# A change to a kernel

A Trainium2 kernel in raw Bass. Each change is traced through the code before it is run; then its result is given, and at the end why.

## The inputs

From the reference program:

~~~python
D_MODEL = 1024
BATCH = 1
SEQ = 256
DEPTH = 2
N_MIXERS = 2
N_REC_LAYERS = (DEPTH + 1) // 2
N_ATT_LAYERS = DEPTH // 2
EPS = 1e-6
D_RNN = D_MODEL
RG_BLOCKS = 4
RG_BW = D_RNN // RG_BLOCKS
CONV_W = 4
RG_C = 8.0
H_ATT = 16
D_QK = 64
D_V = 64
D_LAT = 128
H_IDX = 8
D_IDX = 64
TOPK_MAX = 256
Q_BLOCK = 128
ATT_SCALE = D_QK ** -0.5
IDX_W_SCALE = (H_IDX ** -0.5) * (D_IDX ** -0.5)
ATT_IN_SPLITS = [H_ATT * D_QK,
                 H_ATT * D_QK + D_LAT,
                 H_ATT * D_QK + D_LAT + H_IDX * D_IDX,
                 H_ATT * D_QK + D_LAT + H_IDX * D_IDX + D_IDX]
ATT_IN_DIM = ATT_IN_SPLITS[-1] + H_IDX
NUM_BUCKETS = 32
MAX_DISTANCE = 128
MAX_EXACT = NUM_BUCKETS // 2
D_FF = 4 * D_MODEL
DEPTH_2 = 1
GRID_W = 64
CTX_LEN = 256
D_BRANCH = D_MODEL // 2
NA_HEAD_DIM = 64
NA_HEADS = D_BRANCH // NA_HEAD_DIM
WIN_ROWS = 8
WIN_COLS = 16
Q_COLS = 16
BAND_COLS = min(Q_COLS + WIN_COLS, GRID_W)
SHORT_CONV_W = 3
CONF_CONV_W = 31
N_BRANCH = 3
NEG_INF = -1e30
def setup_inputs(seed=0):
    out = dict(first_inputs(seed))
    for name, value in second_inputs(seed + 1).items():
        if name != "x":
            out[name + "_2"] = value
    return out
def setup_inputs(seed=0):
    import zlib
    import numpy as np
    out = dict(_drawn_inputs(seed))
    spreads = {}
    factors = {'rec_b_a': 8.0,
     'rec_b_x': 8.0,
     'att_kv_norm_g': 7.488,
     'ctx_2': 2.742,
     'q_norm_g_2': 8.0,
     'k_norm_g_2': 8.0,
     'rpb_2': 52.912,
     'conv_conf_b_2': 8.0,
     'ln_conf_g_2': 5.851,
     'ln_conf_b_2': 25.811}
    for name, (base, spread) in spreads.items():
        noise = np.random.default_rng([zlib.crc32(name.encode()), seed]).standard_normal(out[name].shape)
        drawn = base * np.exp(spread * noise) if base else spread * noise
        out[name] = __import__('jax').numpy.asarray(drawn.astype(out[name].dtype))
    for name, factor in factors.items():
        out[name] = (out[name] * factor).astype(out[name].dtype)
    return out
~~~

## The kernel

This version passes the check below. Parts that the changes do not touch are left out, as marked.

~~~python
from contextlib import ExitStack
import numpy as np
import concourse.bass as bass
from concourse import mybir
F32 = mybir.dt.float32
F32R = mybir.dt.float32r
ACT = mybir.ActivationFunctionType
ALU = mybir.AluOpType
P = 128
S = 256
D = 1024
DT = D // P
FF = 4 * D
FT = FF // P
# ... lines 15 to 20 left out
H_IDX, D_IDX = 8, 64
# ... lines 22 to 27 left out
DB = 512
BT = DB // P
H2 = 8
GRID_W, ROWS, WIN_COLS = 64, S // 64, 16
RPB_R, RPB_C = 15, 31
CC_W = 31
SC_W = 3
MASKED = -1e30
TAKEN = -3e38
UNIT = 2048
# ... lines 38 to 44 stand in the diff
_u = 0
for _n, _c in STAGES:
    U0[_n] = _u
    _u += _c
UNITS = _u
NUNITS = dict(STAGES)
PLAIN = [("xr_first", 2), ("w_ax0", 1), ("w_ax1", 1), ("rec_out", 4)]
N0 = {}
_u = 0
for _n, _c in PLAIN:
    N0[_n] = 2 * _u
    _u += _c
# ... lines 57 to 63 stand in the diff
for _n, _c in FILLS:
    F0[_n] = _u
    _u += _c
G0 = {"cg": 0, "za": 2, "cz": 4, "bz": 6, "gates": 8}
COLS = [("g_mix0", 8), ("g_mlp0", 8), ("g_mix1", 8), ("g_mlp1", 8), ("g_final", 8), ("conv_w", 32), ("conv_b", 8),
        ("b_a", 8), ("b_x", 8), ("lam", 8), ("kv_g", 1), ("g2", 8), ("b_ada", 24), ("q_g", 1), ("k_g", 1),
        ("short_w", 12), ("conf_w", 124), ("conf_b", 4), ("ln_g", 4), ("ln_b", 4)]
C0 = {}
# ... lines 72 to 105 left out
def build(nc, w, plain_w, ada_w, x_in, ctx_in, cond_in, cols_in, wi_in, relb_in, rpb_in, c_ident, c_caus, c_oh, c_grp, c_grpT, c_col,
          rel_scratch, out):
    with ExitStack() as ctx:
        def sb(name, shape, dt=F32, scope=ctx):
            return scope.enter_context(nc.sbuf_tensor(name, shape, dt))
        def sem(name):
            return ctx.enter_context(nc.semaphore(name))
# ... lines 113 to 121 left out
        eps = sb("eps", [P, 1])
        rt = sb("rt", [P, S])
        R = sb("R", [P, 2, S])
        rctx = sb("rctx", [P, S])
# ... lines 126 to 130 left out
        ada_prod = sb("ada_prod", [P, D])
        qg8 = sb("qg8", [P, 1])
# ... lines 133 to 135 left out
        h5_sq, h5_acc, h5_rt, h5_r = (ada_prod[:, i * S:(i + 1) * S] for i in range(4))
        with ExitStack() as room:
            ada_raw = sb("ada_raw", [P, 2, D], F32, room)
            cond = sb("cond", [P, 2, D], F32, room)
        hch = sb("hch", [P, DT, S], F32R)
        hcl = sb("hcl", [P, DT, S], F32R)
        with ExitStack() as room5:
            with ExitStack() as room:
                q2 = sb("q2", [P, BT, S], F32, room)
                kk = sb("kk", [P, BT, 2 * S], F32, room)
                bl = sb("bl", [P, 2, 2, 2 * S], F32, room)
# ... lines 147 to 153 stand in the diff
            nm2 = sb("nm2", [P, 2], F32, room5)
# ... lines 155 to 161 stand in the diff
            bc = sb("bc", [P, BT, S], F32, room5)
            cvp = sb("cvp", [P, BT, S + 2], F32, room5)
            bz = sb("bz", [P, BT, S], F32, room5)
            ca = sb("ca", [P, BT, S], F32, room5)
            cg = sb("cg", [P, BT, S], F32, room5)
# ... lines 167 to 173 stand in the diff
            xr = sb("xr", [P, DT, S + CONV_W - 1], F32, room)
            xc = sb("xc", [P, DT, S], F32, room)
            plain = sb("plain", [P, NR, CH], F32, room)
            gate = sb("gate", [P, DT, S], F32, room)
            ra = sb("ra", [P, DT, S], F32, room)
            iu = sb("iu", [P, DT, S], F32, room)
            tv = sb("tv", [P, DT, S], F32, room)
            a2 = sb("a2", [P, DT, S], F32, room)
# ... lines 182 to 194 left out
        with ExitStack() as room:
# ... lines 196 to 198 left out
            V = sb("V", [P, QB, D], F32, room)
# ... lines 200 to 208 left out
            caus = sb("caus", [P, P + S], F32, room)
# ... lines 210 to 219 left out
        bank = [ctx.enter_context(nc.psum_tensor(f"bank{i}", [P, 512], F32)) for i in range(8)]
        LOGIT = (bank[4], bank[5])
        PAIR = ((bank[4], bank[5]), (bank[2], bank[3]))
        TURN = bank[6]
        OUTB = bank[7]
        names = """xg_ready plain_used cols_loaded consts_loaded rel_loaded w_hi_ready w_lo_ready chunk_used bank_emptied
# ... lines 226 to 231 left out
            ctx_modulated ctx_hi ctx_lo h5_squares h5_sum h5_root h5_ready h5_hi h5_lo consts5_loaded qk_squared qk_sums
            qk_root qk_rstd qk_spread qk_normed logits2_full logits2_read exp2_ready probs2_ready probs2_turned
# ... lines 234 to 236 left out
        S_ = {n: sem(n) for n in names}
# ... lines 238 to 242 left out
        def col(name, i=0, n=1):
            return cols[:, C0[name] + i:C0[name] + i + n]
        def wide(ap, n=2):
            return ap.unsqueeze(1).to_broadcast([P, n, S])
        def two(b):
            return b[:, :].rearrange("p (a n) -> p a n", a=2)
# ... lines 249 to 297 left out
        def _(pool):
# ... lines 299 to 301 left out
            G.memset(eps[:], EPS).then_inc(S_["ones_ready"], 1)
# ... lines 303 to 394 left out
            pool.dma_start(caus[:], c_caus).then_inc(S_["caus_loaded"], 16)
            pool.wait_ge(S_["bank_emptied"], F0["lat"] + 1)
            G.tensor_tensor(csq[:], ci[:, 0], ci[:, 0], ALU.mult).then_inc(S_["c_square"], 1)
            squares_by_pair(x, 4, lambda j: pool.wait_ge(S_["bank_emptied"], F0["att_out"] + j + 1))
            mlp_squares("1")
            def scale_ctx(m):
                if m == 0:
                    pool.wait_ge(S_["rstd_ready"], 3)
                G.tensor_tensor(cx[:, m], cx[:, m], rctx[:], ALU.mult).then_inc(S_["ctx_scaled"], 1)
            squares_by_tile(5, F0["down1"], scale_ctx)
            pool.wait_ge(S_["ctx_modulated"], DT)
            pool.wait_ge(S_["ctx_lo"], DT)
            for dst, src in ((colm[:], c_col), (grp[:], c_grp), (grpT[:], c_grpT)):
                pool.dma_start(dst, src).then_inc(S_["consts5_loaded"], 16)
# ... lines 409 to 428 left out
            for i, (src, name) in enumerate(((kk[:, :, S:2 * S], "ck"), (kk[:, :, 0:S], "k"), (q2[:], "q2"))):
                pool.wait_ge(S_["bank_emptied"], F0[name] + 2)
                G.tensor_tensor(qsq[i][:], src, src, ALU.mult).then_inc(S_["qk_squared"], 1)
            pool.wait_ge(S_["consts5_loaded"], 48)
# ... lines 433 to 439 left out
            pool.wait_ge(S_["short_conv"], BT)
            G.tensor_tensor(bb[:], bb[:], bc[:], ALU.mult).then_inc(S_["yb_ready"], 1)
            pool.wait_ge(S_["outs2_copied"], NG2 // 2)
            G.tensor_tensor(oT[:], oT[:], za[:], ALU.mult).then_inc(S_["ya_ready"], 1)
            pool.wait_ge(S_["conf_centred"], 1)
            G.tensor_tensor(ca[:], cu[:], cu[:], ALU.mult).then_inc(S_["conf_squared"], 1)
        @block.tensor
        def _(pe):
            mmul = nc.tensor.matmul
# ... lines 449 to 458 left out
            def gemm(u0, n, f0, rhs, parity=None, banks=(0, 1), s="bank_emptied", first_wait=None, free=None):
                def unit(q, r):
# ... lines 461 to 466 left out
                    for c in range(2):
                        chunk_ready(q, r, c)
                        for k in range(DT):
                            if first_wait is not None and c == 0 and isinstance(q, int) and q * 4 + r == u0:
                                first_wait(k)
                            mm = acc3(b[:, c * S:(c + 1) * S], (2 * r + c) % 4, k * P, *rhs(k), k == 0, k == DT - 1)
                        mm.then_inc(S_["chunk_used"], 1)
                quads(pe, u0, u0 + n, unit)
            def stage(name, rhs, skip=0, n=None, **kw):
                n = NUNITS[name] - skip if n is None else n
                gemm(U0[name] + skip, n, F0[name] + skip, rhs, **kw)
            def xs(k):
# ... lines 479 to 481 left out
            def square_sum(k):
# ... lines 483 to 486 left out
                mmul(TURN[:, 0:S], ones[:], acc[:, 1], start=False, stop=True).then_inc(S_["sum_in_psum"], 1)
            def plain_gemm(name, unit, f, rhs, first_wait=None):
# ... lines 489 to 491 left out
                for c in range(2):
                    n = N0[name] + 2 * unit + c
                    pe.wait_ge(s_plain[n % NR], 16 * (n // NR + 1))
                    for k in range(DT):
                        if first_wait is not None and c == 0:
                            first_wait(k)
                        mm = mmul(b[:, c * S:(c + 1) * S], plain[:, n % NR, k * P:(k + 1) * P], rhs(k),
                                  start=k == 0, stop=k == DT - 1)
                    mm.then_inc(S_["plain_used"], 1)
            def block_gates(h):
                for i in range(2):
                    n = N0[f"w_ax{h}"] + i
                    pe.wait_ge(s_plain[n % NR], 16 * (n // NR + 1))
                    for e in range(2):
# ... lines 506 to 510 left out
                        for m in range(2):
                            for k in range(2):
                                w0 = (e * 4 + m * 2 + k) * P
                                mm = mmul(bank[2 + b][:, m * S:(m + 1) * S], plain[:, n % NR, w0:w0 + P],
                                          xc[:, 2 * blk + k], start=k == 0, stop=k == 1)
                    mm.then_inc(S_["plain_used"], 1)
# ... lines 517 to 521 left out
            mmul(bank[4][0:H1, 0:RLEN], relb[:], reloh[:], start=True, stop=True).then_inc(S_["rel_psum"], 1)
            gemm(U0["xr"], 1, F0["xr"] + 2, xs, first_wait=lambda k: pe.wait_ge(S_["x_lo_ready"], k + 1))
# ... lines 524 to 532 left out
            def mlp(name, i, ks):
                base = (8, 24)[i]
                stage("up" + name, xs, n=1, first_wait=lambda k: pe.wait_ge(S_["x_lo_ready"], base + k + 1))
# ... lines 536 to 538 left out
                def unit(q, r):
                    half = (r - u0) % 2
# ... lines 541 to 544 left out
                    for c in range(2):
                        chunk_ready(q, r, c)
                        for k in range(8):
# ... lines 548 to 550 left out
                            mm = acc3(b[:, 0:S], (2 * r + c) % 4, k * P, hhi[:, kt], hlo[:, kt], kt == 0, kt == FT - 1)
                        mm.then_inc(S_["chunk_used"], 1)
# ... lines 553 to 559 left out
            stage("lat", xs, n=1, first_wait=lambda k: pe.wait_ge(S_["x_lo_ready"], 16 + k + 1))
# ... lines 561 to 563 left out
            for k in range(DT):
                mmul(OUTB[0:2 * H_IDX, 0:S], wihl[:, k], xh[:, k], start=k == 0, stop=False)
                mm = mmul(OUTB[0:2 * H_IDX, 0:S], wihl[:, k], xl[:, k], start=False, stop=k == DT - 1)
            mm.then_inc(S_["wi_psum"], 1)
            pe.wait_ge(S_["c_square"], 1)
            pe.wait_ge(S_["root_ready"], 4)
            mmul(TURN[:, 0:S], ones[:], csq[:], start=True, stop=True).then_inc(S_["c_sum"], 1)
            def dots(g):
# ... lines 572 to 575 left out
                for i in range(2):
                    mm = mmul(LOGIT[g % 2][:, i * nk:(i + 1) * nk], ci[lo:lo + 64, 1 + 2 * j + i, b * P:(b + 1) * P],
                              ci[lo:lo + 64, 5, 0:nk], start=True, stop=True)
                mm.then_inc(S_["dots_full"], 1)
            pe.wait_ge(S_["bank_emptied"], F0["lat"] + 3)
            for j in range(4):
                dots(2 * j)
                if j == 0:
                    pe.wait_ge(S_["wi_rows"], 1)
                    pe.wait_ge(S_["consts_loaded"], 16)
                    for b in range(QB):
                        for i in range(2):
                            mm = mmul(OUTB[:, S + b * H_IDX:S + (b + 1) * H_IDX], wit[:, b * P:(b + 1) * P],
                                      ident[0:2 * H_IDX, i * H_IDX:(i + 1) * H_IDX], start=i == 0, stop=i == 1)
                    mm.then_inc(S_["wi_cols"], 1)
# ... lines 591 to 596 left out
            for j in range(DT):
                mm = acc3(bank[j // 2][:, (j % 2) * S:(j % 2 + 1) * S], (2 * u) % 4, j * P, cnh[:], cnl[:], True, True)
                if j in (1, 3, 5):
                    mm.then_inc(S_["k_full"], 1)
            mm.then_inc(S_["chunk_used"], 1)
            chunk_ready(0, 0, 2 * u + 1)
            sl = (2 * u + 1) % 4
            for b in range(QB):
                for hf in range(2):
# ... lines 606 to 611 left out
                    mm = mmul(dst, cnh[:, tok], wl, start=False, stop=True)
                    if 2 * b + hf < 3:
                        mm.then_inc(S_["v_full"], 1)
            mm.then_inc(S_["chunk_used"], 1)
            def logits(g):
# ... lines 617 to 624 left out
                for i in range(nt):
                    for e in range(2):
                        lo = 64 * e
                        mm = mmul(PAIR[g % 2][e][:, i * nk:(i + 1) * nk], qT[lo:lo + 64, t0 + i, b * P:(b + 1) * P],
                                  kT[lo:lo + 64, t0 + i, 0:nk], start=False, stop=i == nt - 1)
                mm.then_inc(S_["logits_full"], 1)
            def turn(src, depth, ready, copied, done, g):
# ... lines 632 to 634 left out
                for i in range(4):
                    mm = nc.tensor.transpose(TURN[:, i * P:(i + 1) * P], src[:, g % depth, i * P:(i + 1) * P], ident[:])
                mm.then_inc(S_[done], 1)
            def outs(g):
# ... lines 639 to 642 left out
                for i in range(nt):
                    for kb in range(nk // P):
                        for e in range(2):
                            j, f0 = (2 * i + e) * (nk // P) + kb, (t0 + i) * P + 64 * e
                            mm = mmul(OUTB[64 * e:64 * e + 64, i * P:(i + 1) * P], V[:, kb, f0:f0 + 64],
                                      pT[:, g % 2, j * P:(j + 1) * P], start=kb == 0, stop=kb == nk // P - 1)
                mm.then_inc(S_["outs_full"], 1)
# ... lines 650 to 662 left out
            stage("att_out", hcs)
            mlp("1", 1, 4)
            stage("ck", hcs, n=1, first_wait=lambda k: pe.wait_ge(S_["ctx_lo"], k + 1))
            pe.wait_ge(S_["h5_squares"], DT)
            mmul(OUTB[:, 0:S], ones[:], h5_acc, start=True, stop=True).then_inc(S_["h5_sum"], 1)
            square_sum(5)
            stage("ck", hcs, skip=1)
            def values(name, rh, rlo, unit):
# ... lines 671 to 673 left out
                for c in range(2):
                    chunk_ready(0, 0, 2 * u + c)
                    sl = (2 * u + c) % 4
                    for i in range(2):
                        k = 4 * unit + 2 * c + i
                        wh, wl = whi[:, sl, i * 512:(i + 1) * 512], wlo[:, sl, i * 512:(i + 1) * 512]
                        for b in range(QB):
                            tok = slice(b * P, (b + 1) * P)
                            dst = bank[(f0 + b) % 2][:, :]
                            mmul(dst, rh[:, k, tok], wh, start=k == 0, stop=False)
                            mmul(dst, rh[:, k, tok], wl, start=False, stop=False)
                            mm = mmul(dst, rlo[:, k, tok], wh, start=False, stop=k == DT - 1)
                    mm.then_inc(S_["chunk_used"], 1)
# ... lines 687 to 710 stand in the diff
                    pe.wait_ge(S_["qk_normed"], 6)
                else:
                    pe.wait_ge(S_["logits2_read"], 2 * p)
                for e in range(2):
                    lo = 64 * e
                    mmul(LOGIT[e][:, :], q2[lo:lo + 64, t, b * P:(b + 1) * P], kk[lo:lo + 64, t], start=True, stop=True)\
                        .then_inc(S_["logits2_full"], 1)
            def outs2(p):
                t = p // 2
                pe.wait_ge(S_["turned2_copied"], 2 * p + 2)
                if p:
                    pe.wait_ge(S_["outs2_copied"], p)
                for kb in range(4):
                    for e in range(2):
                        mm = mmul(OUTB[64 * e:64 * e + 64, 0:P], vv[:, kb, t * P + 64 * e:t * P + 64 * e + 64],
                                  pT2[:, e, kb * P:(kb + 1) * P], start=kb == 0, stop=kb == 3)
                mm.then_inc(S_["outs2_full"], 1)
# ... lines 728 to 735 left out
            def with_attention(name, first=0):
                for i in range(first, NUNITS[name]):
                    if name in G0:
                        gemm(U0[name] + i, 1, G0[name] + i, xs, banks=(2, 3), s="act_bank_emptied")
                    else:
                        stage(name, xs, skip=i, n=1)
                    attend(U0[name] + i)
            with_attention("ca", 1)
            for name in ("cg", "za", "cz", "bb", "bc", "bv", "bz"):
                with_attention(name)
            for i in range(5):
                gemm(U0["gates"] + i, 1, G0["gates"] + i, xs, banks=(2, 3), s="act_bank_emptied")
                attend(U0["gates"] + i)
            pe.wait_ge(S_["conf_conv"], 1)
            for t in range(BT):
                mm = mmul(TURN[:, 0:S], ones[:], cu[:, t], start=t == 0, stop=t == BT - 1)
            mm.then_inc(S_["conf_sum"], 1)
            for i in range(5, 7):
                gemm(U0["gates"] + i, 1, G0["gates"] + i, xs, banks=(2, 3), s="act_bank_emptied")
            pe.wait_ge(S_["conf_squared"], 1)
            for t in range(BT):
                mm = mmul(OUTB[:, 0:S], ones[:], ca[:, t], start=t == 0, stop=t == BT - 1)
            mm.then_inc(S_["conf_var"], 1)
            gemm(U0["gates"] + 7, 5, G0["gates"] + 7, xs, banks=(2, 3), s="act_bank_emptied")
            for i, name in enumerate(("out_a", "out_b", "out_c")):
                pe.wait_ge(S_["ys_lo"], i + 1)
                for j in range(4):
                    emptied(F0[name] + j)
                    C = 2 * U0[name] + j
                    chunk_ready(0, 0, C)
                    for m in range(2):
                        for k in range(BT):
                            mm = acc3(bank[(F0[name] + j) % 2][:, m * S:(m + 1) * S], C % 4, (m * BT + k) * P,
                                      xh[:, YS[i] + k], xl[:, YS[i] + k], k == 0, k == BT - 1)
                    mm.then_inc(S_["chunk_used"], 1)
# ... lines 771 to 779 left out
        def _(act):
            A = nc.scalar.activation
            ch = Chain(act, S_["act_chain"])
            def split_chunk(q, c):
# ... lines 784 to 787 left out
                A(whi[:, sl], raw[:, sl], ACT.Copy).then_inc(S_["w_hi_ready"], 1)
# ... lines 789 to 796 left out
            def ahead(u):
                next_split(u // 4, u % 4)
            def x_hi(t, g):
                A(xh[:, t], x[:, t], ACT.Copy, scale=col(g, t)).then_inc(S_["x_hi_ready"], 1)
            def root(k):
# ... lines 802 to 804 left out
                A(rt[:], TURN[:, 0:S], ACT.Sqrt, bias=eps[:], scale=1.0 / D).then_inc(S_["root_ready"], 1)
# ... lines 806 to 809 left out
            for t in range(DT):
                act.wait_ge(s_x[t // 2], 16)
                A(gate[:, t], x[:, t], ACT.Copy, scale=col("g_mix0", t)).then_inc(S_["xg_ready"], 1)
# ... lines 813 to 817 left out
            A(lamt[:, 2], lamt[:, 1], ACT.Ln, bias=ones[:, 0:1]).then_inc(S_["lam_parts"], 1)
            A(lamt[:, 3], col("lam", 0, 8), ACT.Relu, scale=-1.0).then_inc(S_["lam_parts"], 1)
            root(0)
            split(0, 1)
            def gelu(j):
                act.wait_ge(S_["bank_emptied"], F0["gate"] + j + 1)
                A(gate[:, 2 * j:2 * j + 2], gate[:, 2 * j:2 * j + 2], ACT.Gelu_apprx_tanh).then_inc(S_["gate_ready"], 1)
            def sigmoids(h):
                for i, (dst, b) in enumerate(((ra, "b_a"), (iu, "b_x"))):
                    act.wait_ge(S_["plain_used"], N0[f"w_ax{h}"] + i + 1)
                    for e in range(4):
                        t = 4 * h + e
                        A(dst[:, t], bank[2 + 2 * i + e // 2][:, (e % 2) * S:(e % 2 + 1) * S], ACT.Sigmoid,
                          bias=col(b, t)).then_inc(S_["rg_bank_read"], 1)
# ... lines 832 to 836 left out
            def decays(h):
                ch.wait()
                for t in range(4 * h, 4 * h + 4):
                    A(ra[:, t], ra[:, t], ACT.Exp, scale=lamt[:, 5, t:t + 1]).then_inc(S_["decay_ready"], 1)
            def rg_root(n):
                act.wait_ge(S_["one_minus_a2"], n + 1)
                A(a2[:, 2 * n:2 * n + 2], tv[:, 2 * n:2 * n + 2], ACT.Sqrt).then_inc(S_["rg_scale"], 1)
            act.wait_ge(S_["cond_loaded"], 16)
            A(cond[:], cond[:], ACT.Silu).then_inc(S_["cond_ready"], 1)
# ... lines 846 to 867 left out
            def mlp(name, k, g_next, base):
                u0, f0 = U0["up" + name], F0["up" + name]
                def unit(q, r):
# ... lines 871 to 877 left out
                    A(hhi[:, bass.ds(q * 8 + 2 * (r - u0), 2)], tq[:, r % 2], ACT.Square).then_inc(S_["h_hi"], 1)
                quads(act, u0, u0 + NUNITS["up" + name], unit)
                for m in range(DT):
# ... lines 881 to 888 left out
                    if name == "1":
                        act.wait_ge(S_["ctx_modulated"], m + 1)
                        A(hch[:, m], cx[:, m], ACT.Copy).then_inc(S_["ctx_hi"], 1)
            mlp("0", 1, "g_mix1", 0)
            act.wait_ge(S_["wi_loaded"], 16)
            A(wihl[:, :, 0:H_IDX], wiw[:], ACT.Copy).then_inc(S_["wi_hi"], 1)
# ... lines 895 to 897 left out
            A(identr[:], ident[:], ACT.Copy).then_inc(S_["identr_ready"], 1)
# ... lines 899 to 901 left out
            A(crt[:], TURN[:, 0:S], ACT.Sqrt, bias=eps[:], scale=1.0 / LAT).then_inc(S_["c_root"], 1)
            for g in range(8):
# ... lines 904 to 909 left out
                A(rl[:, g % 2, 0:2 * n], LOGIT[g % 2][:, 0:2 * n], ACT.Relu).then_inc(S_["dots_relu"], 1)
                if g == 1:
                    act.wait_ge(S_["c_normed"], 1)
                    A(cnh[:], cn[:], ACT.Copy).then_inc(S_["c_hi"], 1)
            ahead(U0["ukuv"])
            for j in range(4):
# ... lines 916 to 919 left out
                A(kT[:, 2 * j:2 * j + 2], two(bank[j]), ACT.Copy).then_inc(S_["kv_emptied"], 1)
            for j in range(4):
# ... lines 922 to 925 left out
                A(V[:, j // 2, (j % 2) * 512:(j % 2 + 1) * 512], bank[j][:, :], ACT.Copy).then_inc(S_["kv_emptied"], 1)
            def softmax(g):
                b, t0, nt, nk = GROUPS[g]
                act.wait_ge(S_["logits_read"], g + 1)
                for i in range(2 * nt):
# ... lines 931 to 934 left out
                    sl = slice(i * nk, (i + 1) * nk)
                    ins = A(pt[:, g % 3, sl], lt[:, g % 2, sl], ACT.Exp, scale=-1.0, bias=nm[:, g % 2, i:i + 1],
                            accum_out=den[:, g % 2, i:i + 1])
                ins.then_inc(S_["exp_ready"], 1)
            def copy_turned(g):
# ... lines 940 to 942 left out
                A(pT[:, g % 2], TURN[:, :], ACT.Copy).then_inc(S_["turned_copied"], 1)
            for g in range(NG + 3):
# ... lines 945 to 948 left out
                if g >= 3:
                    act.wait_ge(S_["outs_full"], g - 2)
                    b, t0, nt, nk = GROUPS[g - 3]
                    A(hch[:, t0:t0 + nt, b * P:(b + 1) * P], OUTB[:, 0:nt * P].rearrange("p (a n) -> p a n", n=P),
                      ACT.Copy).then_inc(S_["outs_hi"], 1)
            for j in range(4):
                ahead(U0["att_out"] + j)
                act.wait_ge(S_["bank_emptied"], F0["att_out"] + j + 1)
# ... lines 957 to 959 left out
            ahead(U0["ck"])
            act.wait_ge(S_["h5_sum"], 1)
            A(h5_rt, OUTB[:, 0:S], ACT.Sqrt, bias=eps2[:], scale=1.0 / D).then_inc(S_["h5_root"], 1)
            root(5)
            def h5_hi(t):
                act.wait_ge(S_["h5_ready"], t + 1)
                A(xh[:, t], x5(t), ACT.Copy).then_inc(S_["h5_hi"], 1)
            ahead(U0["ck"] + 1)
            for t in range(2):
                h5_hi(t)
            ahead(U0["cv"])
            for t in range(2, 5):
                h5_hi(t)
# ... lines 973 to 983 stand in the diff
                if g >= 4:
                    act.wait_ge(S_["probs2_turned"], g - 3)
                if g >= 2:
                    act.wait_ge(S_["probs2_ready"], g - 1)
                A(pt2[:, g % 4], lt2[:, g % 2], ACT.Exp, scale=-1.0, bias=nm2[:, g % 2:g % 2 + 1],
                  accum_out=den2[:, g % 2:g % 2 + 1]).then_inc(S_["exp2_ready"], 1)
            def copy_turned2(g):
# ... lines 991 to 993 left out
                A(pT2[:, g % 2], TURN[:, :], ACT.Copy).then_inc(S_["turned2_copied"], 1)
            def copy_out2(p):
                t, b = p // 2, p % 2
                act.wait_ge(S_["outs2_full"], p + 1)
                A(oT[:, t, b * P:(b + 1) * P], OUTB[:, 0:P], ACT.Copy).then_inc(S_["outs2_copied"], 1)
# ... lines 999 to 1007 left out
            def empty(name, i, dst, fn):
                act.wait_ge(S_["chunk_used"], 2 * (U0[name] + i) + 2)
                A(dst[:, 2 * i:2 * i + 2], two(bank[2 + (G0[name] + i) % 2]), fn).then_inc(S_["act_bank_emptied"], 1)
            dsts = {"cg": (cg, ACT.Sigmoid), "za": (za, ACT.Silu), "cz": (cz, ACT.Silu), "bz": (bz, ACT.Silu)}
            ahead(U0["ca"] + 1)
            attend(U0["ca"] + 1)
            for name in ("cg", "za", "cz", "bb", "bc", "bv", "bz"):
                for i in range(2):
                    ahead(U0[name] + i)
# ... lines 1017 to 1019 left out
            for i in range(5):
                ahead(U0["gates"] + i)
# ... lines 1022 to 1027 left out
            def ys_hi(i):
                act.wait_ge(S_[("ya_ready", "yb_ready", "yc_ready")[i]], 1)
                A(xh[:, YS[i]:YS[i] + 4], (oT, bb, cu)[i][:], ACT.Copy).then_inc(S_["ys_hi"], 1)
            for i in range(5, 12):
                ahead(U0["gates"] + i)
# ... lines 1033 to 1035 left out
                if i == 7:
                    act.wait_ge(S_["conf_var"], 1)
                    act.wait_ge(S_["rstd_ready"], 6)
                    A(rt[:], OUTB[:, 0:S], ACT.Sqrt, bias=eps[:], scale=1.0 / DB).then_inc(S_["conf_root"], 1)
                if i == 8:
                    ys_hi(0)
                if i == 9:
                    act.wait_ge(S_["conf_normed"], 1)
                    for t in range(BT):
                        A(cu[:, t], cu[:, t], ACT.Silu, scale=col("ln_g", t), bias=col("ln_b", t))\
# ... lines 1046 to 1052 left out
            for j in range(4):
                act.wait_ge(S_["merged_ready"], j + 1)
                A(hch[:, 2 * j:2 * j + 2], merged[:, 2 * j:2 * j + 2], ACT.Copy).then_inc(S_["merged_hi"], 1)
# ... lines 1056 to 1058 left out
        def _(dve):
# ... lines 1060 to 1074 left out
            def ahead(u):
                next_split(u // 4, u % 4)
# ... lines 1077 to 1156 left out
            V_.tensor_copy(relt[:], bank[4][0:H1, 0:RLEN]).then_inc(S_["rel_table"], 1)
# ... lines 1158 to 1218 left out
            def mlp(name, i, k, g_next, base):
# ... lines 1220 to 1241 left out
                for m in range(DT):
# ... lines 1243 to 1264 left out
                    if name == "1":
                        dve.wait_ge(S_["bank_emptied"], F0["down1"] + m + 1)
# ... lines 1267 to 1360 left out
            def outs_lo(g):
                b, t0, nt, nk = GROUPS[g]
                dve.wait_ge(S_["outs_hi"], g + 1)
                t, tok = slice(t0, t0 + nt), slice(b * P, (b + 1) * P)
                ins = V_.tensor_tensor(hcl[:, t, tok], OUTB[:, 0:nt * P].rearrange("p (a n) -> p a n", n=P),
# ... lines 1366 to 1376 left out
            for j in range(4):
                ahead(U0["att_out"] + j)
                add_to_x("att_out", j, x[:, 2 * j:2 * j + 2])
# ... lines 1380 to 1392 left out
            ch.link(V_.tensor_tensor(gfs[:], gs[:, :, 0], col("g_final", 0, DT), ALU.mult))
            ch.link(V_.tensor_tensor(gf2[:], col("g_final", 0, DT), col("g_final", 0, DT), ALU.mult))
            ch.link(V_.tensor_scalar(gf2[:], gf2[:], EPS, None, ALU.add))
            mlp("1", 1, 4, None, 0)
            ahead(U0["ck"])
            def copy_out(name, j, dst):
                full(U0[name] + j)
                emptied(V_.tensor_copy(dst, two(bank[(F0[name] + j) % 2])))
            def h5(t):
                if t == 0:
                    dve.wait_ge(S_["consts5_loaded"], 48)
# ... lines 1404 to 1409 left out
            ahead(U0["ck"] + 1)
            copy_out("ck", 0, kk[:, 0:2, S:2 * S])
            for t in range(2):
                h5(t)
            copy_out("ck", 1, kk[:, 2:4, S:2 * S])
            ahead(U0["cv"])
            for t in range(2, DT):
                h5(t)
            h5_lo(DT - 1)
            ahead(U0["cv"] + 1)
            def copy_values(name, a):
                full(U0[name] + 1)
                for b in range(QB):
                    emptied(V_.tensor_copy(vv[:, a + b], bank[(F0[name] + b) % 2][:, :]))
            copy_values("cv", 2)
            for i in range(2):
# ... lines 1426 to 1447 stand in the diff
                    dve.wait_ge(S_["exp2_ready"], g - 1)
                e, b = g % 2, g // 2 % 2
                dve.wait_ge(S_["bias2_ready"], 2 * (g // 4) + e + 1)
                V_.tensor_tensor_reduce(lt2[:, g % 2], LOGIT[g % 2][:, :], bl[:, e, b], -1.0, 3e38, ALU.add,
                                        ALU.min, nm2[:, g % 2:g % 2 + 1]).then_inc(S_["logits2_read"], 1)
            def norm_probs2(g):
                dve.wait_ge(S_["exp2_ready"], g + 1)
                ch.link(V_.reciprocal(rden2[:, g % 2:g % 2 + 1], den2[:, g % 2:g % 2 + 1]))
# ... lines 1456 to 1465 left out
            taps = [(k, t) for k in range(CC_W) for t in range(BT)]
            marks = {}
            def conf_taps(n):
                for _ in range(min(n, len(taps))):
                    k, t = taps.pop(0)
                    wk = col("conf_w", k * BT + t)
# ... lines 1472 to 1478 left out
            ahead(U0["ca"] + 1)
            copy_out("ca", 1, ca[:, 2:4])
            attend(U0["ca"] + 1)
            for name in ("cg", "za", "cz", "bb", "bc", "bv", "bz"):
                for i in range(2):
                    u = U0[name] + i
                    ahead(u)
                    t2 = slice(2 * i, 2 * i + 2)
# ... lines 1487 to 1490 left out
                    if name == "bv":
# ... lines 1492 to 1495 left out
                        emptied(V_.tensor_tensor(cvp[:, t2, 1:S + 1], bc[:, t2], two(bank[(F0[name] + i) % 2]), ALU.mult))
                    attend(u)
                    if name == "za" and i == 0:
                        dve.wait_ge(S_["act_bank_emptied"], G0["cg"] + 2)
                        dve.wait_ge(S_["bank_emptied"], F0["ca"] + 2)
                        dve.wait_ge(S_["borders5_ready"], 5)
                        dve.wait_ge(S_["qk_sums"], 1)
                        ch.link(V_.tensor_tensor(up[:, :, CC_W // 2:CC_W // 2 + S], ca[:], cg[:], ALU.mult))
                    if u >= U0["za"]:
                        conf_taps(8)
            dve.wait_ge(S_["bank_emptied"], F0["bv"] + 2)
            for k in range(SC_W):
                for t in range(BT):
# ... lines 1509 to 1524 left out
            for i in range(12):
# ... lines 1526 to 1538 left out
                if i == 5:
                    dve.wait_ge(S_["conf_sum"], 1)
                    dve.wait_ge(S_["conf_conv"], 1)
                    V_.scalar_tensor_tensor(cu[:], wide(TURN[:, 0:S], BT), -1.0 / DB, cu[:], ALU.mult, ALU.add)\
                        .then_inc(S_["conf_centred"], 1)
                if i == 6:
                    rstd(5, R[:, 0])
                    for t in range(DT):
                        ins = V_.scalar_tensor_tensor(x[:, t], x[:, t], col("g_final", t), R[:, 0], ALU.mult, ALU.mult)
                    ch(ins)
                if i == 8:
# ... lines 1550 to 1552 left out
                    V_.tensor_tensor(cu[:], cu[:], wide(R[:, 0], BT), ALU.mult).then_inc(S_["conf_normed"], 1)
                if i == 9:
                    ys_lo(0)
                if i == 10:
                    dve.wait_ge(S_["conf_act"], BT)
                    V_.tensor_tensor(cu[:], cu[:], cz[:], ALU.mult).then_inc(S_["yc_ready"], 1)
# ... lines 1559 to 1565 left out
            for i, name in enumerate(("out_a", "out_b", "out_c")):
                for j in range(4):
                    if j % 2 == 0:
                        ahead(U0[name] + j // 2)
                    dve.wait_ge(S_["chunk_used"], 2 * U0[name] + j + 1)
                    b = two(bank[(F0[name] + j) % 2])
# ... lines 1572 to 1588 left out
            for j in range(4):
                if j < 3:
                    ahead(U0["w_o2"] + j)
                full(U0["w_o2"] + j)
                for e in range(2):
                    m = 2 * j + e
                    V_.scalar_tensor_tensor(x[:, m], bank[(F0["w_o2"] + j) % 2][:, e * S:(e + 1) * S],
                                            ada[:, 2 * DT + m, 0:1], x[:, m], ALU.mult, ALU.add)\
                        .then_inc(S_["out_ready"], 1)
def bucket(dist):
    import math
    n = np.maximum(dist, 0)
    nf = np.maximum(n, 1).astype(np.float32)
    large = 16 + (np.log(nf / np.float32(16)) / np.float32(math.log(128 / 16)) * np.float32(16)).astype(np.int32)
# ... lines 1603 to 1619 stand in the diff
def lay_weights(i):
    g = {}
    w_in = i["rec_w_in"][0]
    xr, g["gate"] = tiles(w_in[:, D:]), tiles(w_in[:, :D])
    g["xr_first"], g["xr"] = xr[:2], xr[2:]
    w_a, w_x = (i[k][0].reshape(4, 2, P, 2, P).transpose(2, 0, 3, 1, 4).reshape(1, P, 2, CH) for k in ("rec_w_a", "rec_w_x"))
    for h in range(2):
        g[f"w_ax{h}"] = np.concatenate([w_a[:, :, h], w_x[:, :, h]], 2)
# ... lines 1628 to 1633 left out
    g["lat"] = tiles(np.concatenate([wa[:, qe:qie], wa[:, qie:kie], wa[:, qie:kie]], 1))
    g["q"] = tiles(wa[:, :qe])
    g["ukuv"] = np.concatenate([i["att_w_uk"][0].transpose(2, 0, 1).reshape(P, D),
                                i["att_w_uv"][0].transpose(1, 0, 2).reshape(P, D)], 1)[None]
    g["att_out"] = tiles(i["att_w_o"][0])
# ... lines 1639 to 1643 left out
    g["k"] = g["ck"] = tiles(part(1))
    g["v"] = g["cv"] = by_token(part(2))
    g["q2"], g["ca"], g["cg"], g["za"], g["cz"] = (tiles(part(n)) for n in (0, 8, 9, 3, 10))
    g["bb"], g["bc"], g["bv"], g["bz"] = (tiles(part(n)) for n in (4, 5, 6, 7))
    g["gates"] = tiles(z[:, 11 * DB:])
    for n in "abc":
        g["out_" + n] = i[f"w_out_{n}_2"][0].reshape(BT, P, 2, 4, P).transpose(2, 1, 3, 0, 4).reshape(2, P, UNIT)
    g["w_o2"] = tiles(i["w_o_2"][0])
    def chunks(stages):
        units = np.concatenate([g[n] for n, _ in stages])
        return np.ascontiguousarray(units.reshape(-1, P, 2, CH).transpose(0, 2, 1, 3).reshape(-1, P, CH))
    return chunks(STAGES), chunks(PLAIN)
def lay_cols(i):
    def c(v):
        v = np.asarray(v).reshape(-1, P)
        return v.T
    parts = {"g_mix0": i["norm_mix_g"][0], "g_mlp0": i["norm_mlp_g"][0], "g_mix1": i["norm_mix_g"][1],
# ... lines 1661 to 1663 left out
             "q_g": np.tile(i["q_norm_g_2"][0], 2), "k_g": np.tile(i["k_norm_g_2"][0], 2),
             "short_w": i["conv_short_w_2"][0], "conf_w": i["conv_conf_w_2"][0], "conf_b": i["conv_conf_b_2"][0],
             "ln_g": i["ln_conf_g_2"][0], "ln_b": i["ln_conf_b_2"][0]}
    return np.ascontiguousarray(np.concatenate([c(parts[n]) for n, _ in COLS], 1))
def by_feature(a):
    return np.ascontiguousarray(np.asarray(a).reshape(S, DT, P).transpose(2, 1, 0))
def kernel(**inputs):
    import concourse.bacc as bacc
    from concourse.bass_utils import run_bass_kernel_spmd as run
    i = {k: np.asarray(v) for k, v in inputs.items()}
    ident, caus, oh, grp, grpT, colm = constants()
# ... lines 1675 to 1677 left out
    arrays = {
        "weights": weights, "plain_w": plain, "ada_w": np.ascontiguousarray(ada), "x_in": by_feature(i["x"][0]),
# ... lines 1680 to 1682 left out
        "relb_in": np.ascontiguousarray(i["rel_bias"]), "rpb_in": np.tile(i["rpb_2"], (GRID_W, 1, 1, 1)),
# ... lines 1684 to 1692 left out
~~~

## The check

Each version is built for the chip and then run in the instruction-level simulator with its race detector on. The run must end, and the outputs must be finite and agree with the reference within bounds. A version can fail by a data race, a semaphore race, a deadlock, NaN or inf, wrong values, a read of memory that it has not written, or a refusal by the build. The simulator fills memory that was never written with NaN and refuses most reads of bytes that still belong to an earlier tile. The race detector takes semaphore waits and drains, with what follows from them, as order. Queue order serves between TensorE's matmuls and transposes, except in the row-tile case below; on another engine it does not order a compute instruction's write after an earlier compute instruction's read, whatever the distance. It also counts as data races, when nothing orders them, two engines on one PSUM bank and 32-partition quadrant, reads included; two matmuls from different row tiles of one tiling mode into one bank and quadrant; and two Pool instructions in which different Q7 cores both read or both write the same 16 partitions, the cores being counted from each operand's start partition. A wait on an engine's compute instruction covers its earlier compute instructions. Most reads of SBUF or PSUM bytes last written under another tensor's name are refused, padding included.

## Change 1, to the kernel above

~~~diff
--- before.py
+++ after.py
@@ -38,7 +38,7 @@
 CH = 1024
 STAGES = [("xr", 2), ("gate", 4), ("up0", 16), ("down0", 16),
           ("lat", 3), ("q", 4), ("ukuv", 1), ("att_out", 4), ("up1", 16), ("down1", 16),
-          ("ck", 2), ("cv", 2), ("k", 2), ("v", 2), ("q2", 2), ("ca", 2), ("cg", 2), ("za", 2), ("cz", 2),
+          ("ck", 2), ("cv", 2), ("k", 2), ("q2", 2), ("v", 2), ("ca", 2), ("cg", 2), ("za", 2), ("cz", 2),
           ("bb", 2), ("bc", 2), ("bv", 2), ("bz", 2), ("gates", 12), ("out_a", 2), ("out_b", 2), ("out_c", 2),
           ("w_o2", 4)]
 U0 = {}
@@ -57,7 +57,7 @@
 NPLAIN = 2 * _u
 NR = 4
 FILLS = [("xr", 4), ("gate", 4), ("rec_out", 4), ("up0", 16), ("down0", 8), ("lat", 3), ("q", 4),
-         ("att_out", 4), ("up1", 16), ("down1", 8), ("ck", 2), ("cv", 2), ("k", 2), ("v", 2), ("q2", 2), ("ca", 2),
+         ("att_out", 4), ("up1", 16), ("down1", 8), ("ck", 2), ("cv", 2), ("k", 2), ("q2", 2), ("v", 2), ("ca", 2),
          ("bb", 2), ("bc", 2), ("bv", 2), ("out_a", 4), ("out_b", 4), ("out_c", 4), ("w_o2", 4)]
 F0 = {}
 _u = 0
@@ -147,7 +147,7 @@
             gt = sb("gt", [P, 3 * DT, S], F32, room5)
             vv = sb("vv", [P, 4, DB], F32, room5)
             colm = sb("colm", [P, S], F32, room5)
-            grp = sb("grp", [P, 12, 24], F32, room5)
+            grp = sb("grp", [P, 3, 32], F32, room5)
             lt2 = sb("lt2", [P, 2, 512], F32, room5)
             pt2 = sb("pt2", [P, 4, 512], F32, room5)
             pT2 = sb("pT2", [P, 2, 512], F32, room5)
@@ -155,7 +155,7 @@
             den2 = sb("den2", [P, 2], F32, room5)
             rden2 = sb("rden2", [P, 2], F32, room5)
             with ExitStack() as room:
-                grpT = sb("grpT", [24, 12, P], F32, room)
+                grpT = sb("grpT", [P, 3, P], F32, room)
             oT = sb("oT", [P, BT, S], F32, room5)
             za = sb("za", [P, BT, S], F32, room5)
             bb = sb("bb", [P, BT, S], F32, room5)
@@ -167,7 +167,7 @@
             up = sb("up", [P, BT, S + CC_W - 1], F32, room5)
             cu = sb("cu", [P, BT, S], F32, room5)
             cz = sb("cz", [P, BT, S], F32, room5)
-        rq, rqi = rctx[0:24], ada_prod[0:24, 0:S]
+        rq, rqi = rctx[:], ada_prod[:, 0:S]
         merged = vv[:].rearrange("p a (b n) -> p (a b) n", b=2)
         qsq = (cu, cz, bz)
         with ExitStack() as room:
@@ -687,24 +687,22 @@
             values("cv", hch, hcl, 0)
             values("cv", hch, hcl, 1)
             stage("k", xs, first_wait=lambda k: pe.wait_ge(S_["h5_lo"], k + 1))
+            stage("q2", xs)
             values("v", xh, xl, 0)
+            pe.wait_ge(S_["consts5_loaded"], 48)
+            for s in range(3):
+                pe.wait_ge(S_["qk_squared"], s + 1)
+                for t in range(BT):
+                    mm = mmul(OUTB[32 * t:32 * t + 32, 0:S], grp[:, s], qsq[s][:, t], start=s == 0, stop=s == 2)
+            mm.then_inc(S_["qk_sums"], 1)
             values("v", xh, xl, 1)
-            stage("q2", xs)
-            pe.wait_ge(S_["consts5_loaded"], 48)
-            for j in range(12):
-                if j % 4 == 0:
-                    pe.wait_ge(S_["qk_squared"], j // 4 + 1)
-                mm = mmul(OUTB[0:24, 0:S], grp[:, j], qsq[j // 4][:, j % 4], start=j == 0, stop=j == 11)
-            mm.then_inc(S_["qk_sums"], 1)
+            pe.wait_ge(S_["qk_rstd"], 1)
+            for s, t, b, half in ((1, 0, 2, 0), (1, 1, 3, 0), (1, 2, 4, 0), (1, 3, 5, 0), (2, 0, 6, 0), (2, 1, 7, 0),
+                                  (0, 2, 4, 1), (0, 3, 5, 1), (0, 0, 2, 1), (0, 1, 3, 1), (2, 2, 6, 1), (2, 3, 7, 1)):
+                rows = slice(32 * t, 32 * t + 32)
+                mm = mmul(bank[b][:, half * S:(half + 1) * S], grpT[rows, s], rqi[rows], start=True, stop=True)
+            mm.then_inc(S_["qk_spread"], 1)
             stage("ca", xs, n=1)
-            pe.wait_ge(S_["qk_rstd"], 1)
-            for i in range(6):
-                if i >= 2:
-                    pe.wait_ge(S_["qk_normed"], i - 1)
-                for e in range(2):
-                    dst = bank[2 + i % 2][:, e * S:(e + 1) * S]
-                    mm = mmul(dst, grpT[:, 2 * i + e], rqi, start=True, stop=True)
-                mm.then_inc(S_["qk_spread"], 1)
             def logits2(p):
                 t, b = p // 2, p % 2
                 if p == 0:
@@ -973,11 +971,13 @@
             ahead(U0["cv"] + 1)
             for t in range(5, DT):
                 h5_hi(t)
-            for name in ("k", "v", "q2"):
+            for name in ("k", "q2"):
                 for i in range(2):
                     ahead(U0[name] + i)
+            ahead(U0["v"])
             act.wait_ge(S_["qk_sums"], 1)
-            A(rq, OUTB[0:24, 0:S], ACT.Sqrt, bias=eps[0:24], scale=1.0 / 64).then_inc(S_["qk_root"], 1)
+            A(rq, OUTB[:, 0:S], ACT.Sqrt, bias=eps[:], scale=1.0 / 64).then_inc(S_["qk_root"], 1)
+            ahead(U0["v"] + 1)
             ahead(U0["ca"])
             def softmax2(g):
                 act.wait_ge(S_["logits2_read"], g + 1)
@@ -1426,22 +1426,22 @@
                 ahead(U0["k"] + i)
                 copy_out("k", i, kk[:, 2 * i:2 * i + 2, 0:S])
             for i in range(2):
-                ahead(U0["v"] + i)
-            copy_values("v", 0)
-            for i in range(2):
                 ahead(U0["q2"] + i)
                 copy_out("q2", i, q2[:, 2 * i:2 * i + 2])
-            ahead(U0["ca"])
+            ahead(U0["v"])
             dve.wait_ge(S_["qk_root"], 1)
             V_.reciprocal(rqi, rq).then_inc(S_["qk_rstd"], 1)
+            ahead(U0["v"] + 1)
+            copy_values("v", 0)
+            ahead(U0["ca"])
+            dve.wait_ge(S_["qk_spread"], 1)
+            for i in range(6):
+                if i < 4:
+                    dst, g, spread = kk[:, i], col("k_g"), bank[2 + i][:, :]
+                else:
+                    dst, g, spread = q2[:, i - 4:i - 1:2], qg8[:], two(bank[2 + i])
+                V_.scalar_tensor_tensor(dst, dst, g, spread, ALU.mult, ALU.mult).then_inc(S_["qk_normed"], 1)
             copy_out("ca", 0, ca[:, 0:2])
-            for i in range(6):
-                dve.wait_ge(S_["qk_spread"], i + 1)
-                e = 2 * (i % 2)
-                dst = (kk[:, e:e + 2, S:2 * S], kk[:, e:e + 2, 0:S], q2[:, e:e + 2])[i // 2]
-                g = qg8[:] if i >= 4 else col("k_g")
-                V_.scalar_tensor_tensor(dst, dst, g, two(bank[2 + i % 2]), ALU.mult, ALU.mult)\
-                    .then_inc(S_["qk_normed"], 1)
             def read_logits2(g):
                 dve.wait_ge(S_["logits2_full"], g + 1)
                 if g >= 2:
@@ -1603,17 +1603,17 @@
     return np.where(n < 16, n, np.minimum(large, NB - 1))
 def constants():
     ar = np.arange
-    grp = np.zeros((P, 12, 24), np.float32)
-    for j in range(12):
-        grp[0:64, j, 2 * j] = 1
-        grp[64:, j, 2 * j + 1] = 1
+    grp = np.zeros((P, 3, 32), np.float32)
+    for s in range(3):
+        grp[0:64, s, 2 * s] = 1
+        grp[64:, s, 2 * s + 1] = 1
     caus = np.concatenate([np.where(ar(P)[None] <= ar(P)[:, None], 0, MASKED),
                            np.where(ar(S)[None] <= P + ar(P)[:, None], 0, MASKED)], 1).astype(np.float32)
     oh = (bucket(S - 1 - ar(RLEN))[None] == ar(NB)[:, None]).astype(np.float32)
     qc, kc = ar(P)[:, None] % GRID_W, ar(S)[None] % GRID_W
     start = np.clip(qc - WIN_COLS // 2, 0, GRID_W - WIN_COLS)
     colm = np.where((kc >= start) & (kc < start + WIN_COLS), 0, MASKED).astype(np.float32)
-    return np.eye(P, dtype=np.float32), caus, oh, grp, np.ascontiguousarray(grp.transpose(2, 1, 0)), colm
+    return np.eye(P, dtype=np.float32), caus, oh, grp, np.tile(grp.transpose(2, 1, 0), (4, 1, 1)), colm
 def tiles(a, m=None):
     K, N = a.shape
     return a.reshape(K // P, P, N // S, 2, P).transpose(2, 1, 3, 0, 4).reshape(N // S, P, -1)
~~~

### Trace

1. Hunks in order.
- STAGES, FILLS: "q2" and "v" swap. With F0["ck"]=67 (4+4+4+16+8+3+4+4+16+8 = 71 recounted: 4,8,12,28,36,39,43,47,63,71, so F0["ck"]=71): cv 73, k 75, q2 77, v 79, ca 81.
- `grp` becomes [P,3,32], `grpT` becomes [P,3,P].
- `rq`, `rqi` widen from 24 to 128 partitions of `rctx`, `ada_prod[:, 0:S]`.
- PE: q2 before v; sum matmuls into `OUTB[32t:32t+32]`; twelve spread matmuls, K=32, into banks 2 to 7, one `qk_spread` increment.
- ACT: `ahead` order; Sqrt over all of `OUTB[:, 0:S]`.
- DVE: copy order, reciprocal earlier, one wait on `qk_spread`, six normalisations reading banks 2 to 7, then `copy_out("ca", 0, ...)`.
- `constants`: new `grp`, `grpT` tiled four times.

2. Space. `grp` goes from 12·24·4 = 1152 B to 3·32·4 = 384 B; `grpT` from 12·128·4 = 6144 B to 1536 B per partition. Both shrink. `grpT` lives in a closed `room`, so `oT` and later tensors overlay it; a smaller `grpT` overlays less. `oT` is first written by `copy_out2`, after logits2, which wait on `qk_normed` 6 and so follow the spread. Host shapes: transpose gives [32,3,128], tiled to [128,3,128], matching.

3. Weight order. `chunks(STAGES)` follows STAGES; PE consumes k, q2, v, ca; ACT and DVE `ahead` calls run k0, k1, q2 0, q2 1, v0, v1, ca0. All agree. Fill parity: q2 uses banks 1, 0 (77, 78); v uses banks 1, 0 (79, 80); `copy_out` and `copy_values` use the same `F0` expression. `bank_emptied` increments come in DVE order k, q2, v, ca, matching FILLS.

4. Deadlock? Pool squares wait `bank_emptied` 73, 77, 79; the q2 copies give 79 before DVE `ahead(U0["v"])`. PE `values("v",0)` needs chunks from `ahead(U0["v"])`, issued on ACT and DVE before their `qk_sums`/`qk_root` waits. Then sums, ACT root, DVE reciprocal, both `ahead(v+1)`, PE `values("v",1)`, DVE `copy_values`. DVE `ahead(U0["ca"])` precedes the `qk_spread` wait; its slots (chunks mod 4) were last used by v0, already consumed. The body of `next_split` is left out. No cycle appears in the printed lines.

5. Sum matmuls and written-bits. s=0, t=0..3 carry `start=True`, each on quadrant t of bank 7. The Trainium skill, "PSUM — Partial Sum Buffer", states that such a matmul clears bits only for its bank and the quadrants it writes, and that groups in different quadrants are independent. s=1, 2 accumulate. K is 128, so these are column tiles of one row group. All 128 partitions × 256 columns are written; row 32t+2s+h holds the head sum, rows 6..31 hold zero, sqrt(eps) is finite. The v accumulation open in banks 0 and 1 is not touched. The previous OUTB reader, `h5_root`, precedes `h5_hi`/`h5_lo`, on which stage k waits.

6. `rq`, `rqi` under their own names. `rctx` was read by `scale_ctx` long before; `rqi` equals `h5_sq` in `ada_prod`. Partitions 0..23 were already overwritten here; the extra partitions have the same readers, all upstream of `h5_lo` and hence of `qk_sums`. Closed.

7. Values. Spread (s,t) gives partition p the value `rqi[32t+2s+(p>=64)]`. `qsq` order is ck (s=0), k (s=1), q2 (s=2). `kk[:, i]` is [k | ck]; bank 2+i has half 0 = (1,i), half 1 = (0,i). Correct for i=0..3. i=4: `q2[:, 0:3:2]` is tiles 0, 2; bank 6 holds (2,0), (2,2). i=5: `q2[:, 1:4:2]` is tiles 1, 3; bank 7 holds (2,1), (2,3). Correct. Each `start=True` clears only bits, and nothing accumulates.

8. Row tiles. `grpT[rows, s]` and `rqi[rows]` start at partition 32t, K=32, M=128, so t is the row tile and every output covers all four quadrants. Bank to row tile:
- bank 2: t=0, 0; bank 3: t=1, 1; bank 4: t=2, 2; bank 5: t=3, 3.
- bank 6: (2,0,6,0) is t=0, the 5th matmul; (2,2,6,1) is t=2, the 11th.
- bank 7: (2,1,7,0) is t=1, the 6th; (2,3,7,1) is t=3, the 12th.
Question: does anything order the two writes into bank 6? The loop has no wait and its only increment is `mm.then_inc(S_["qk_spread"], 1)` after the twelfth. The same PSUM page states that different row tiles cannot access one bank at the same time and that software must synchronise them; disjoint columns do not help. All twelve have the same 32×128 tile shape, so one tiling mode. The check grants queue order between TensorE instructions except across row tiles, and names this case as a race. Five matmuls in between add no semaphore or drain. Banks 6 and 7 each hold an unordered pair, on every schedule.

9. Earlier users of banks 2 to 7. Bank 7: the ACT Sqrt read is ordered before the spread by `qk_root`, `qk_rstd`, `pe.wait_ge(S_["qk_rstd"], 1)`. Bank 6: `root(5)` reads TURN on ACT before that Sqrt, covered by the same chain. Banks 2 to 5: attention readers finish before `att_out`; the down1 bank lines are left out, but its DVE readers precede the reciprocal. Closed.

10. Later writers. Stage "ca" unit 0 writes bank 81 % 2 = 1, not among those being read. logits2(0) waits `qk_normed` 6 before banks 4, 5, and turns, outs2 and the gemms on banks 2, 3 follow it on PE. DVE reads wait `qk_spread` 1, which sits on the last matmul; the Trainium skill, "TensorE: Matmul & The Clock Gate", states matmuls end in program order. Each normalisation has one PSUM tensor input, which is legal.

11. Removed waits. `qk_normed` i−1 guarded reuse of banks 2, 3, no longer reused. DVE's in-place writes to `kk`, `q2` follow Pool's reads through `qk_squared`, `qk_sums`, `qk_root`. `qk_spread` now reaches 1 and is waited at 1.

12. Weighing. Operand start partitions 0, 32, 64, 96 are legal tile positions, so no refusal follows from the printed lines. Values, semaphores and progress close. The unordered writes from row tiles 0 and 2 into bank 6, and 1 and 3 into bank 7, are certain; the run should stop there with a data race.

Verdict before the run: it fails with a data race (chance of passing: 14 in 100).

### Result

The version failed with a data race.

~~~text
PsumBankConflict: PSUM bank conflict (core 0): PE WRITE(bank6) and the earlier PE WRITE(bank6) both use PSUM bank 6, partitions 0-31, and nothing orders them: the earlier instruction is PE instruction #4656 and engine PE is only synchronized with PE instructions through #4627. PSUM collision: two Tensor Engine matmuls from different row tiles (stationary operands at SBUF partitions 0 and 64, tiling mode 32x128) write the same PSUM bank quadrant (partitions 0-127 and 0-127) without ordering. The PE array runs different row tiles of one tiling mode concurrently; on trn2 this is NRT error 1004 (PSUM_COLLISION) at 4 or more fp32 columns per matmul and silently wrong sums at 1-2 columns.
Prior Instruction I-4518 :  PE Matmult out=[dt.float32@bank6_set:[[512, 128], [1, 256]]] in=[dt.float32@ada_prod_set:[[1024, 32], [1, 256]], dt.float32@grpT_set+256:[[384, 32], [1, 128]]] start_tensor_calc=True stop_tensor_calc=True tile_size=(32, 128) tile_position=(0, 0) 
Current Instruction I-4524 :  PE Matmult out=[dt.float32@bank6_set+256:[[512, 128], [1, 256]]] in=[dt.float32@ada_prod_set+65536:[[1024, 32], [1, 256]], dt.float32@grpT_set+24832:[[384, 32], [1, 128]]] start_tensor_calc=True stop_tensor_calc=True tile_size=(32, 128) tile_position=(64, 0) 
~~~

## Trying a fix

Step 8 found this fault: the message's bank 6 pair at SBUF partitions 0 and 64, tiling mode 32x128, is (2,0,6,0) and (2,2,6,1). Bank 7 has the same slip. A completion wait between the halves must order each pair; three blocks per row tile cannot fill whole banks.

~~~diff
--- before.py
+++ after.py
@@ -701,5 +701,9 @@
                                   (0, 2, 4, 1), (0, 3, 5, 1), (0, 0, 2, 1), (0, 1, 3, 1), (2, 2, 6, 1), (2, 3, 7, 1)):
                 rows = slice(32 * t, 32 * t + 32)
+                if (s, t) == (2, 2):
+                    pe.wait_ge(S_["qk_spread"], 1)
                 mm = mmul(bank[b][:, half * S:(half + 1) * S], grpT[rows, s], rqi[rows], start=True, stop=True)
+                if (s, t) == (2, 1):
+                    mm.then_inc(S_["qk_spread"], 1)
             mm.then_inc(S_["qk_spread"], 1)
             stage("ca", xs, n=1)
@@ -1435,5 +1439,5 @@
             copy_values("v", 0)
             ahead(U0["ca"])
-            dve.wait_ge(S_["qk_spread"], 1)
+            dve.wait_ge(S_["qk_spread"], 2)
             for i in range(6):
                 if i < 4:
~~~

The sixth matmul raises `qk_spread` to 1, covering the first writes of banks 6 and 7; the eleventh waits for it. The twelfth raises it to 2, which DVE now awaits. Banks 2 to 5 each keep one row tile. The first increment precedes the PE wait and the second follows it, so neither a semaphore race nor a deadlock arises. The remaining risk is a later fault that the stop hid, such as overlays moved by the 768 B smaller `grp`. Chance of passing: 87 in 100.

The patched version passed the check.

The run confirms that no other fault stops the patched version in the simulator; it was not run on a chip. The patch cures the fault and gives up only the freedom of the last two spread matmuls to start before the first six complete. The "must order each pair" above is too strong: separate banks for the row tiles would also do, though three blocks per row tile, if all are held at once, take two banks each, all eight in total. The bank 7 pair was never tested alone.

## Why change 1 failed

The rule comes from the Trainium skill, "PSUM — Partial Sum Buffer": different row tiles must not access one bank at the same time, software must synchronise them, and disjoint columns do not help. Before the change `grpT[:, 2 * i + e]` always started at partition 0, so queue order sufficed.

A chip is exposed too: that page reports error 1004 at four or more fp32 columns, and these write 256. Whether two matmuls six apart really overlap on a chip was not tested.

The trace in hindsight. Step 8 decided it, naming the reported pair in bank 6. Its second pair, row tiles 1 and 3 in bank 7, is not reported; the patched version orders both pairs with one wait.

Step 1 opens with "F0["ck"]=67"; the value is 71, as corrected in place.

Step 5 calls the K=128 sum matmuls column tiles "of one row group". A K of 128 spans all four 32-row groups, which makes them one row tile; its conclusion stands.

Steps 4, 6, 9 and 10 rest partly on left-out lines: `next_split`, the readers of `h5_sq`, the down1 banks, `attend`. The patched version keeps the sums, `rq`, `rqi` and the `ahead` order, and its pass settles the outcome of these steps for the simulator. Step 4 takes `ahead(U0["v"])` to feed `values("v", 0)`; the printed `if j < 3:` before `ahead(U0["w_o2"] + j)` suggests that `ahead(u)` splits unit u + 1, so that call would feed `values("v", 1)`. On that reading the slots of `ahead(U0["ca"])` were last used by unit 1 of v, not by v0 as step 4 says; PE consumes that unit before the spread as well. Progress holds either way.

To carry over. When a change slices matmul operands with K below 128 at different start partitions, tabulate PSUM bank and quadrant against row tile. Where one bank and quadrant is written from two row tiles of one tiling mode, the second write must be ordered after the first has completed, by a semaphore wait or a drain or by what follows from them, even at disjoint columns; otherwise the row tiles need separate banks or quadrants.
